# A change to a kernel

A Trainium2 kernel in Tile. Each change is traced through the code before it is run; then its result is given, and at the end why.

## The inputs

From the reference program:

~~~python
D_MODEL = 1024
BATCH = 1
SEQ = 1024
DEPTH = 1
GRID_W = 64
CTX_LEN = 256
D_HY = D_MODEL // 4
D_HG = D_MODEL // 2
D_FN = D_MODEL // 4
D_MIX = D_HY + D_HG + D_FN
HY_ORDER = 2
HY_SHORT_CONV = 3
HY_BANDS = 16
HY_EMB_DIM = 1 + 2 * HY_BANDS
HY_FILTER_HIDDEN = 64
HY_DECAY_TARGET = 1e-2
HY_FAST_DECAY_PCT = 0.3
HY_SLOW_DECAY_PCT = 1.5
D_HY_PROJ = (HY_ORDER + 1) * D_HY
HG_HEAD_DIM = 128
HG_HEADS = D_HG // HG_HEAD_DIM
HG_CHUNK = 64
HG_PROJ = 5 * D_HG
FN_GROUPS = 4
FN_GROUP_DIM = D_FN // FN_GROUPS
D_PROJ = D_HY_PROJ + HG_PROJ + D_FN
N_EXPERTS = 16
N_GROUPS = 4
EXPERTS_PER_GROUP = N_EXPERTS // N_GROUPS
TOP_K = 2
D_EXPERT = 512
N_MOD = 6
RMS_EPS = 1e-6
POS_BASE = 10000.0
kernel_name = "hybrid_hyena_hgrn2_fnet_moe_dit"
~~~

The reference program's inputs, by name, type and shape:

~~~text
x: float32 [1, 1024, 1024]
c: float32 [1, 1024]
ctx: float32 [1, 256, 1024]
c_ctx: float32 [1024]
ada_w: float32 [1, 1024, 6144]
ada_b: float32 [1, 6144]
norm1_g: float32 [1, 1024]
norm2_g: float32 [1, 1024]
w_in: float32 [1, 1024, 3584]
w_out: float32 [1, 1024, 1024]
hy_conv_w: float32 [1, 3, 768]
hy_conv_b: float32 [1, 768]
hy_filt_w1: float32 [1, 33, 64]
hy_filt_b1: float32 [1, 64]
hy_filt_w2: float32 [1, 64, 64]
hy_filt_b2: float32 [1, 64]
hy_filt_w3: float32 [1, 64, 1024]
hy_filt_freq: float32 [1, 64]
hy_bias: float32 [1, 2, 256]
hy_norm_g: float32 [1, 256]
hg_lower_bounds: float32 [1, 2, 512]
hg_norm_g: float32 [1, 512]
fn_w: float32 [1, 4, 64, 64]
fn_b: float32 [1, 256]
fn_norm_g: float32 [1, 256]
router_w: float32 [1024, 16]
router_b: float32 [16]
moe_w_gate: float32 [1, 16, 1024, 512]
moe_w_up: float32 [1, 16, 1024, 512]
moe_w_down: float32 [1, 16, 512, 1024]
final_norm_g: float32 [1024]
~~~

## The kernel

This version passes the check below. Parts that the changes do not touch are left out, as marked.

~~~python
import math
from contextlib import ExitStack
import numpy as np
import concourse.bass as bass
import concourse.tile as tile
from concourse import mybir
F32 = mybir.dt.float32
F32R = mybir.dt.float32r
I32 = mybir.dt.int32
U32 = mybir.dt.uint32
BF = mybir.dt.bfloat16
U8 = mybir.dt.uint8
AF = mybir.ActivationFunctionType
OP = mybir.AluOpType
PS = bass.MemoryType.PSUM
DR = bass.MemoryType.DRAM
P = 128
D = 1024
KD = D // P
H = P // 2
L = 1024
NT = L // P
LC = 256
EPS = 1e-6
NE = 16
# ... lines 26 to 37 left out
def hilo(a):
    a = np.asarray(a, np.float64)
    hi = round_hi(a.astype(np.float32))
    lo = round_hi((a - hi.astype(np.float64)).astype(np.float32))
# ... lines 42 to 113 left out
def begun(task):
    first = next(task)
    def rest():
        yield first
        yield from task
    return rest()
SEQ = [x for h in range(4) for x in (("k", h, 10 + h), ("k", h, 14 + h), ("q", h, 6 + h), ("g", h, 22 + h))]
def next_proj(ct=None):
    cts = [x[2] for x in SEQ]
# ... lines 123 to 132 stand in the diff
N2POOL = (1, 3, 5, 7)
N2LAST = 512
N2Q = lambda nc: nc.sync
class Weave:
    def __init__(self, tc):
        self.tc = tc
        self.clock = dict(pe=0.0, dve=0.0, act=0.0, pool=0.0, dma=0.0)
        self.done = {}
        self.ends = {}
    def load(self, name, us, at=0.0):
# ... lines 143 to 145 left out
    def start(self, t):
        kind, *x = t[2]
        if kind == "need":
            return -1.0 if x[0] in self.done else None
# ... lines 150 to 154 left out
    def step(self, t, s, live):
# ... lines 156 to 159 left out
        elif kind in ("v", "bg"):
            end = []
            for e, us in x[0].items():
                if us:
                    c[e] = max(c[e], t[1]) + us
                    end.append(c[e])
            end = max(end, default=t[1]) + LAT * len(end)
            if kind == "v":
                t[1] = end
            elif x[1]:
                self.ends[x[1]] = end + x[2]
# ... lines 171 to 184 left out
    def more(self, task, lead):
        if not lead:
            return next(task, None)
        with self.tc.high_priority(offset=lead):
# ... lines 189 to 193 left out
    def run(self, *tasks, lead=()):
        live = []
        at = max(self.clock[e] for e in ("pe", "dve", "act"))
        for self.n, g in enumerate(tasks):
            self.begin(g, at, live, self.n, lead[self.n] if lead else 0)
        while live:
            s, _, t = min((s, t[3], t) for t in live if (s := self.start(t)) is not None)
# ... lines 201 to 210 left out
class Kern:
# ... lines 212 to 214 left out
        self.io = io
# ... lines 216 to 220 left out
    def split(self, hi, lo, src, eng="act", leng="dve"):
        nc = self.nc
        if eng == "act":
            nc.scalar.activation(hi, src, AF.Copy)
        else:
            nc.vector.tensor_copy(hi, src)
        if leng == "dve":
            nc.vector.tensor_sub(lo, src, hi)
        else:
            nc.gpsimd.tensor_tensor(lo, src, hi, op=OP.subtract)
    def mm3(self, out, lh, ll, rh, rl, start, stop):
        nc = self.nc
        nc.tensor.matmul(out, lh, rh, start=start, stop=False)
        nc.tensor.matmul(out, lh, rl, start=False, stop=False)
        nc.tensor.matmul(out, ll, rh, start=False, stop=stop)
    def consts(self):
        nc, io, p = self.nc, self.io, self.pp
        self.ident = p.tile([P, P], F32, name="ident")
# ... lines 239 to 242 left out
        self.ones = self.onesr.bitcast(F32)
        nc.vector.tensor_scalar(self.onesr, self.ident, 0.0, 1.0, op0=OP.mult, op1=OP.add)
        self.half = p.tile([P, 1], F32, name="half")
# ... lines 246 to 254 left out
    def filters(self):
        tc = self.tc
        with tc.tile_pool(name="flo", bufs=1, side="right") as p:
# ... lines 258 to 261 left out
            with tc.tile_pool(name="mlp", bufs=1, side="right") as q:
                yield from self.filter_mlp(q, hh, hl, sdh, sdl)
            with tc.tile_pool(name="flt", bufs=1, side="right") as q:
# ... lines 265 to 267 left out
        nc, io = self.nc, self.io
# ... lines 269 to 311 left out
    def filter_spectra(self, p, o, hh, hl, sdh, sdl):
        nc, io = self.nc, self.io
# ... lines 314 to 359 left out
        for b in range(4):
            th, tl = self.conv_table("fw", b, behind=self.aws[1 + b][3][:, 0, :1] if o == 0 and b < 2 else None)
            half = []
            for par in range(2):
                ps = self.bank()
                for j in range(2):
# ... lines 366 to 369 left out
                    last = par == 1 and j == 1
# ... lines 371 to 386 left out
    def conv_table(self, kind, b, at=None, behind=None):
        nc, io = self.nc, self.io
# ... lines 389 to 398 left out
        nc, io, p = self.nc, self.io, self.pp
# ... lines 400 to 407 left out
        nc, io = self.nc, self.io
        ps = self.bank(name="adaps")
# ... lines 410 to 462 left out
        nc, io = self.nc, self.io
# ... lines 464 to 473 left out
    def rstd(self, pool, ss, d, name, eps=EPS, bufs=2):
        vec = self.nc.vector
        sh = list(ss.shape)
# ... lines 477 to 482 left out
        for _ in range(3):
# ... lines 484 to 496 left out
        xt = self.nrm.tile([P, D], F32, name="xt", bufs=8)
# ... lines 498 to 503 left out
        xs = []
# ... lines 505 to 512 left out
                xt = p.tile([P, D], F32, name="xt", bufs=2)
# ... lines 514 to 557 left out
        hi, lo = tiles()
        for xs, r, g0, gn in groups:
            yield from self.norm1_out(xs, r, g0, gn, hi, lo, which)
    def load_w(self, ct, leng="dve"):
        nc = self.nc
        raw = self.wp.tile([P, KD, P], F32, name="wraw", bufs=1)
        nc.sync.dma_start(raw, self.io["win"][ct])
        wh = self.wp.tile([P, KD, P], F32R, name="wh", bufs=2)
        wl = self.wp.tile([P, KD, P], F32R, name="wl", bufs=2)
        self.split(wh, wl, raw, leng=leng)
        return wh, wl
    def w_cost(self, ct, leng="dve"):
        return B(1.2 if leng == "dve" else 0.0, 1.0, 2.3 if leng == "pool" else 0.0, name=("w", ct), late=3.5)
    def next_w(self, ct, leng="dve"):
        if ct not in self.wq:
            self.wq[ct] = self.load_w(ct, leng)
    def proj(self, ct, after=None, leng="dve"):
# ... lines 575 to 579 left out
        wh, wl = self.wq.pop(ct)
# ... lines 581 to 592 left out
    def hyena_in(self, ct, after, pool, tag, leng="dve"):
# ... lines 594 to 611 left out
        for i, fn in enumerate((nc.vector.tensor_add, nc.vector.tensor_sub)):
# ... lines 613 to 630 left out
        r5 = p.tile([1, 256], F32, tag="be", name="r5", bufs=2)
# ... lines 632 to 717 left out
                be = p.tile([P, 256], F32, name="be", bufs=2)
# ... lines 719 to 727 left out
    def chan_rstd(self, pool, ys, d, tag="t4", eps=EPS):
# ... lines 729 to 792 left out
        nc, io, p = self.nc, self.io, self.fnp
# ... lines 794 to 813 left out
    def proj_out(self, cts, after=None):
# ... lines 815 to 824 left out
        nc, io, p = self.nc, self.io, self.fnp
# ... lines 826 to 835 left out
        tl = p.tile([P, 4, 2, 258], F32R, name="ftl")
# ... lines 837 to 860 left out
        ys = []
# ... lines 862 to 911 left out
        nc.scalar.activation(lf, lf, AF.Ln, scale=0.5, bias=self.half)
# ... lines 913 to 938 left out
    def ctx_states(self, p):
# ... lines 940 to 942 left out
        on = p.tile([P, LC], F32, name="on")
# ... lines 944 to 946 left out
        for h in range(4):
# ... lines 948 to 967 left out
            ex = p.tile([P, 2, LC], F32, name="ec", bufs=1)
# ... lines 969 to 972 left out
            ex = ex.rearrange("p d t -> p (d t)")
# ... lines 974 to 983 left out
        ps = self.bank(P, 2 * LC, name="kcps")
# ... lines 985 to 997 left out
    def hg_setup(self):
        nc, p, io = self.nc, self.hgv, self.io
# ... lines 1000 to 1007 left out
        zero = self.v[:, 0:2].rearrange("p a b -> p (a b)")
        nc.gpsimd.memset(zero, 0.0)
        nc.sync.dma_start(self.x1dr[2 * L :], zero)
    def head_in(self, heads):
        nc = self.nc
        vec = nc.vector
# ... lines 1014 to 1020 left out
        for kind, h, ct in SEQ:
            if h not in heads:
                continue
            after = next_proj(ct)
# ... lines 1025 to 1080 left out
    def forget(self, r, d, x, z, pool, flag):
        nc = self.nc
        vec = nc.vector
# ... lines 1084 to 1096 left out
        nc.scalar.activation(n, n, AF.Ln, scale=0.5, bias=self.half)
        yield V(3.6)
        vec.scalar_tensor_tensor(n, x, 0.0, n, op0=OP.min, op1=OP.add)
# ... lines 1100 to 1104 left out
        here, prev = (slice(1, P), slice(0, P - 1)) if d == 0 else (slice(0, P - 1), slice(1, P))
# ... lines 1106 to 1115 left out
    def head(self, h):
        nc, p = self.nc, self.hgp
        vec = nc.vector
        hs = slice(h * P, h * P + P)
        r = self.hd[h]
        nf, nb, bf, bb, q = r["n", 0], r["n", 1], r["b", 0], r["b", 1], r["q"]
# ... lines 1122 to 1126 left out
        def half(x, i, hh, f):
            return x[:, f * 512 : f * 512 + 512].rearrange("p (n two h) -> p n two h", two=2, h=hh)[:, :, i]
        def level_exp(hh, f):
# ... lines 1130 to 1133 left out
            ek, eq = ee[:, 0], ee[:, 1]
# ... lines 1135 to 1147 left out
        ex = []
        def more(n):
# ... lines 1150 to 1156 left out
        for d, (n, b, e) in enumerate(((nf, bf, 127), (nb, bb, 0))):
# ... lines 1158 to 1182 left out
            prev = None
            for c in range(NT) if d == 0 else range(NT - 1, -1, -1):
# ... lines 1185 to 1188 left out
                prev = c
# ... lines 1190 to 1194 left out
        for i, (hh, f) in enumerate(steps + [(0, 0), (0, 1)]):
            yield from more(i + 4)
            c0 = f * 512
            if hh:
                yield ("wait", ("ex", i))
                yield V(0.0 if hh in POOL_Q else 0.6, 0, 1.2 if hh in POOL_Q else 0.0)
                ek, eq = ex[i]
                level_ops(hh, f, eq)
            else:
                ek, eq = r["ks"][:, c0 : c0 + 512], q[:, c0 : c0 + 512]
# ... lines 1205 to 1282 left out
    def out_w(self, i, k):
# ... lines 1284 to 1286 left out
        for f in range(2):
            c = slice(f * 512, f * 512 + 512)
            raw = p.tile([P, 512], F32, name="woraw", bufs=2)
            nc.sync.dma_start(raw, self.io["wout"][k][:, c])
            nc.gpsimd.tensor_tensor(raw, raw, self.gate[:, c], op=OP.mult)
            self.split(h[:, c], l[:, c], raw)
        return h, l
    def out_y(self, ks, c):
        p = self.mxp
        raw = p.tile([P, 4, P], F32, name="yraw", bufs=2)
        n = 3 if ks[3] == 5 else 4
        for i in range(0, n, 2):
            m = min(2, n - i)
            self.nc.sync.dma_start(raw[:, i : i + m], self.ydr[ks[i] : ks[i] + m][:, :, c].rearrange("k p t -> p k t"))
        h = p.tile([P, 4, P], F32R, name="yoh", bufs=2)
        l = p.tile([P, 4, P], F32R, name="yol", bufs=2)
        self.split(h[:, :n], l[:, :n], raw[:, :n])
        if n == 3:
            self.split(h[:, 3], l[:, 3], self.y3[:, c])
        return h, l
    def mix(self, part):
        nc, p = self.nc, self.mxp
        ks = ((0, 1, 6, 7), (2, 3, 4, 5))[part]
        if part == 0:
            self.gate = self.bcast_row(p, self.mods[0:1, 0:D], "gate")
# ... lines 1312 to 1315 left out
        for i, k in enumerate(ks):
            yield B(1.2, 1.0, 2.5, name="wo")
            w.append(self.out_w(i, k))
        ys = []
        def ahead(t):
            ys.append(self.out_y(ks, slice(t * P, t * P + P)))
            if part == 0:
                x = p.tile([P, D], F32, name=f"xr{t}")
# ... lines 1324 to 1330 stand in the diff
            yield from self.norm2_setup()
        for t in range(NT):
            x = self.xr[t]
            for f in range(2):
                c = slice(f * 512, f * 512 + 512)
                ps = self.pbank(name="mxps")
                for i in range(4):
                    yield T(0.65)
                    self.mm3(ps, ys[t][0][:, i], ys[t][1][:, i], w[i][0][:, c], w[i][1][:, c], i == 0, i == 3)
# ... lines 1340 to 1347 left out
    def router_setup(self):
        yield ("need", "head0")
        nc, p, q = self.nc, self.pp, self.hgp
        vec = nc.vector
        rw = q.tile([P, KD, NE], F32, name="rw")
        nc.sync.dma_start(rw, self.io["rw"])
        ab = q.tile([P, 2, KD], F32, name="ab")
# ... lines 1355 to 1357 left out
        vec.scalar_tensor_tensor(ab[:, 1], ab[:, 1], 1.0, self.pcol("g2", 0, KD), op0=OP.add, op1=OP.mult)
        self.rwa = self.cs
        vec.tensor_tensor(self.rwa[:, :, :NE], rw, ab[:, 1, :, None].to_broadcast([P, KD, NE]), op=OP.mult)
        vec.tensor_tensor(rw, rw, ab[:, 0, :, None].to_broadcast([P, KD, NE]), op=OP.mult)
        yield T(1.6)
        ps = self.bank(P, NE, name="lbps")
        for k in range(KD):
            nc.tensor.matmul(ps, self.ones, rw[:, k], start=k == 0, stop=k == KD - 1)
        yield V(0.1)
        self.lb = p.tile([P, NE], F32, name="lb")
        vec.tensor_copy(self.lb, ps)
        self.four = p.tile([P, NE], F32, name="four")
# ... lines 1370 to 1373 left out
        nc, io, p, q = self.nc, self.io, self.mxp, self.nm
        def row(src, pool, tag, bufs=1):
# ... lines 1376 to 1383 left out
    def norm2(self, t, x):
        nc, p = self.nc, self.nm
        vec = nc.vector
# ... lines 1387 to 1389 left out
        rows = slice(t * P, t * P + P)
# ... lines 1391 to 1395 left out
        ht = p.tile([P, KD, P], F32, name="ht", bufs=2)
        for f in range(2):
            yield T(0.4)
            ps = self.bank(name="htps")
            for k in range(4):
                kk = 4 * f + k
# ... lines 1402 to 1426 left out
        ps = self.bank(P, P, name="lgps")
# ... lines 1428 to 1434 left out
        ps = self.bank(P, NE, name="lgps")
        nc.tensor.matmul(ps, lt, self.four, start=True, stop=True)
# ... lines 1437 to 1439 left out
    def route(self):
        nc = self.nc
        vec, p = nc.vector, self.rt
        X = mybir.AxisListType.X
        def tl(name, *sh, dt=F32, bufs=1):
            return p.tile([P, *sh], dt, name=name, bufs=bufs)
# ... lines 1446 to 1449 left out
        vec.tensor_reduce(mx, lg, axis=X, op=OP.max)
# ... lines 1451 to 1454 left out
        vec.tensor_reduce(sm, pr, axis=X, op=OP.add)
# ... lines 1456 to 1460 left out
        hi, lo = tl("hi", NT * 4, 2), tl("lo", NT * 4, 2)
        vec.tensor_tensor(hi, s4[:, :, 0::2], s4[:, :, 1::2], op=OP.max)
        vec.tensor_tensor(lo, s4[:, :, 0::2], s4[:, :, 1::2], op=OP.min)
        t1, t2, t3 = (tl(f"t{i}", NT * 4) for i in range(3))
        vec.tensor_tensor(t2, hi[:, :, 0], hi[:, :, 1], op=OP.min)
        vec.tensor_tensor(t3, lo[:, :, 0], lo[:, :, 1], op=OP.max)
        vec.tensor_tensor(t1, hi[:, :, 0], hi[:, :, 1], op=OP.max)
        vec.tensor_tensor(t2, t2, t3, op=OP.max)
        gs = tl("gs", NT, 4)
        vec.tensor_tensor(gs.rearrange("p t g -> p (t g)"), t1, t2, op=OP.add)
        def places(x):
            c = tl("c", NT, 4, 8, dt=BF)
            a, b = x[:, :, None, :].to_broadcast([P, NT, 4, 4]), x[:, :, :, None].to_broadcast([P, NT, 4, 4])
            vec.tensor_tensor(c[:, :, :, 4:], a, b, op=OP.is_equal)
            vec.tensor_tensor(c[:, :, :, :4], a, b, op=OP.is_gt)
            vec.tensor_tensor(c[:, :, :, 4:], c[:, :, :, 4:], self.low[:, None].to_broadcast([P, NT, 4, 4]), op=OP.mult)
            r = tl("r", NT, 4, bufs=2)
            vec.tensor_reduce(r, c, axis=X, op=OP.add)
            return r
        og = tl("og", NT, 4)
        vec.tensor_scalar(og, places(gs), 0.0, None, op0=OP.is_equal)
        vec.tensor_tensor(s4, s4, bc(og[:, :, :, None].rearrange("p t g j -> p (t g) j"), NT * 4, 4), op=OP.mult)
        sg = tl("sg", NT, 4)
        vec.tensor_reduce(sg, sel.rearrange("p t (g j) -> p t j g", j=4), axis=X, op=OP.add)
        m = tl("m", NE, NT)
        two = places(sg)
        vec.tensor_scalar(two, two, 2.0, None, op0=OP.is_lt)
        vec.tensor_tensor(
            m.rearrange("p (g j) t -> p t g j", j=4),
            two[:, :, None, :].to_broadcast([P, NT, 4, 4]),
            og[:, :, :, None].to_broadcast([P, NT, 4, 4]),
# ... lines 1492 to 1494 left out
        pt = self.bank(P, NE * NT, name="totps")
        nc.tensor.matmul(pt, self.ones, mm, start=True, stop=True)
        pw = self.bank(P, NE * NT, name="rankps")
        nc.tensor.matmul(pw, self.tri, mm, start=True, stop=True)
        ex = tl("ex", NE * NT)
        vec.tensor_tensor_scan(ex, self.mt, pt, 0.0, op0=OP.mult, op1=OP.add)
# ... lines 1501 to 1507 stand in the diff
        w = p.tile([P, NE, NT], F32, tag="sel", name="w")
        vec.tensor_tensor(w, self.prob.rearrange("p t e -> p e t"), self.chosen, op=OP.mult)
        tot = p.tile([P, NT], F32, name="tot")
        vec.tensor_reduce(tot, w.rearrange("p e t -> p t e"), axis=mybir.AxisListType.X, op=OP.add)
        vec.reciprocal(tot, tot)
        vec.tensor_tensor(w, w, tot[:, None, :].to_broadcast([P, NE, NT]), op=OP.mult)
        tg = self.tg
        for i in range(3):
            vec.tensor_copy(tg[:, :, :, 2 + i], w)
            if i < 2:
                vec.tensor_tensor(w, w, tg[:, :, :, 2 + i], op=OP.subtract)
    def route_setup(self):
        nc, p = self.nc, self.rp
        self.rb = p.tile([P, NE], F32, name="rb")
        nc.sync.dma_start(self.rb, self.io["rb"].to_broadcast([P, NE]))
        self.tri = p.tile([P, P], F32, name="tri")
        nc.sync.dma_start(self.tri, self.io["tri"])
        self.low = p.tile([P, 4, 4], BF, name="low")
        nc.gpsimd.memset(self.low, 0.0)
        for j in range(1, 4):
            nc.gpsimd.memset(self.low[:, j, :j], 1.0)
        self.mt = p.tile([P, NE * NT], F32, name="mt")
# ... lines 1530 to 1787 stand in the diff
    def final_norm(self, xs, junk, pool=()):
        nc, p = self.nc, self.mp
        ss = p.tile([P, 2], F32, name="fss", bufs=2)[:, : len(xs)]
        for i, x in enumerate(xs):
            nc.scalar.activation(junk[i], x, AF.Square, accum_out=ss[:, i : i + 1])
        r = self.rstd(p, ss, D, "nf")
        for i, x in enumerate(xs):
            if i in pool:
                nc.scalar.activation(x, x, AF.Copy, scale=r[:, i : i + 1])
                nc.gpsimd.tensor_tensor(x, x, self.fg, op=OP.mult)
            else:
                nc.vector.scalar_tensor_tensor(x, x, r[:, i : i + 1], self.fg, op0=OP.mult, op1=OP.mult)
    def final(self, xs, t):
        xs = xs[t : t + 2]
        self.final_norm(xs, [self.xg[2]] * 2, (1,) if t < 6 else ())
        for i, x in enumerate(xs):
            self.nc.sync.dma_start(self.io["out"][(t + i) * P : (t + i + 1) * P], x)
def body(tc, io):
    nc = tc.nc
    with ExitStack() as ctx:
        def pool(name, side=None, es=ctx, **kw):
            return es.enter_context(tc.tile_pool(name=name, bufs=1, side=side, **kw))
        K = Kern(tc, io)
        W = K.weave = Weave(tc)
        K.side = "right"
        K.pp = pool("pp")
        K.small = pool("small")
        mps = ExitStack()
        K.psc = mps.enter_context(tc.tile_pool(name="psc", bufs=4, space=PS))
        K.psp = mps.enter_context(tc.tile_pool(name="psp", bufs=4, space=PS))
        dr = ctx.enter_context(tc.tile_pool(name="dr", bufs=1, space=DR))
        K.kdr = dr.tile([2, 4, P, 1024], F32, name="kdr")
        K.xdr = dr.tile([L, D], F32, name="xdr")
        K.x1dr = dr.tile([2 * L + P, D], F32, name="x1dr")
        K.h2dr = dr.tile([L, D], F32, name="h2dr")
        K.udr = dr.tile([6, P, L], F32, name="udr")
        K.zdr = dr.tile([28, P, L], F32, name="zdr")
        K.zout = set()
        K.ydr = dr.tile([KD, P, L], F32, name="ydr")
        K.mods = dr.tile([1, 4 * D], F32, name="mods")
        K.wq, K.zq = {}, {}
# ... lines 1829 to 1831 left out
        K.hx = hx
        early, tabs, wu = ExitStack(), ExitStack(), ExitStack()
        K.nrm = pool("nrm", es=early)
        K.adap = pool("adap", es=early)
        K.tabp = pool("tab", "right", tabs)
        K.alt = K.tabp.tile([1, 512], F32R, name="alt")
# ... lines 1838 to 1840 left out
        K.aws, K.xts = [], []
# ... lines 1842 to 1849 left out
        K.lg = K.small.tile([P, NT, NE], F32, name="lg")
# ... lines 1851 to 1865 left out
        K.t4 = 4
# ... lines 1867 to 1874 left out
        K.hgv = pool("hgv", "right", right)
        K.hg_setup()
        with ExitStack() as es:
# ... lines 1878 to 1884 left out
            K.hch = cx.tile([P, KD, LC], F32R, name="hch")
            K.hcl = cx.tile([P, KD, LC], F32R, name="hcl")
# ... lines 1887 to 1899 left out
        heads, fn = ExitStack(), ExitStack()
        K.hgs = [pool(f"hg{i}", "right", heads) for i in range(2)]
        K.ptp = pool("pt", "right", heads)
        K.fnp = pool("fnp", "right", fn)
        K.hd = [{} for h in range(4)]
        K.t4 = 2
        def open_heads():
            fn.close()
            K.hgp = pool("hgp", "right", heads)
            K.t4 = 4
        mx, rt, n2, es, mp = ExitStack(), ExitStack(), ExitStack(), ExitStack(), ExitStack()
        def open_mix():
            left.close()
            K.mxp = pool("mx", es=mx)
        def open_moe():
            heads.close()
            right.close()
# ... lines 1917 to 1923 stand in the diff
            yield from K.head_in(range(4))
            yield ("call", open_mix)
            yield from K.mix(0)
        def outs():
            yield from K.fnet()
            yield ("call", open_heads)
            yield from K.heads()
# ... lines 1931 to 1937 stand in the diff
        with es:
            K.mp = pool("mp", es=mp)
            K.moe_setup()
            mps.close()
            K.psm = es.enter_context(tc.tile_pool(name="psm", bufs=1, space=PS))
            K.moe()
            mp.close()
            rt.close()
def lay_out(i):
# ... lines 1947 to 1969 left out
    gate, up = (f[n][0].reshape(NE, 4, 2, P, 2, 256) for n in ("moe_w_gate", "moe_w_up"))
    return dict(
        ident=np.eye(P, dtype=np.float32),
        tri=np.triu(np.ones((P, P), np.float32)) - 1,
# ... lines 1974 to 1991 left out
        gu=c(np.stack([gate, up], 5).transpose(0, 4, 1, 3, 2, 5, 6).reshape(NE, KD, P, D)),
        dn=f["moe_w_down"][0].reshape(NE, 4, P, D),
# ... lines 1994 to 2000 left out
    arrays, io = {}, {}
# ... lines 2002 to 2004 left out
        io[name] = nc.dram_tensor(f"in_{name}_dram", a.shape, mybir.dt.from_np(a.dtype), kind="ExternalInput").ap()
# ... lines 2006 to 2010 left out
~~~

## The check

Each version is built for the chip and then run in the instruction-level simulator with its race detector on. The run must end, and the outputs must be finite and agree with the reference within bounds. A version can fail by a data race, a semaphore race, a deadlock, NaN or inf, wrong values, a read of memory that it has not written, or a refusal by the build. The simulator fills memory that was never written with NaN and refuses most reads of bytes that still belong to an earlier tile. Tile gives a tile its slot at its first write; tiles of one tag take their slots in the order in which the code first writes them, while other ready work may be reordered; a deadlock over slots is found when the kernel is built.

## Change 1, to the kernel above

~~~diff
--- before.py
+++ after.py
@@ -123,10 +123,11 @@
     rest = cts[cts.index(ct) + 1 :] if ct is not None else cts
     return next((x for x in rest if not any(x in l for l in LATER)), None)
 LAT = 0.25
-NR = 19
-NH = 15
-AHEAD = 3
-POOLW = (8, 9, 10)
+ENGINES = [mybir.EngineType[x] for x in ("PE", "Activation", "DVE", "Pool", "SP")]
+NR = 15
+NS = 10
+AHEAD = 8
+POOLW = (1, 4, 7, 10)
 RAWN = (0, 2, 4, 5, 6, 7, 8, 9, 10)
 LEAD = 0
 XAT = (3, 7, 11, 15)
@@ -1324,7 +1325,7 @@
                 nc.sync.dma_start(x, self.xdr[t * P : t * P + P])
                 self.xr.append(x)
             else:
-                self.raw_load(*range(RAWN[t], RAWN[t + 1]))
+                self.loads(RAWN[t + 1])
         yield ("wait", "wo")
         ahead(0)
         if part:
@@ -1501,7 +1502,7 @@
         rm = self.rm.rearrange("p e t -> p (e t)")
         vec.tensor_tensor(rm, ex, pw, op=OP.add)
         vec.tensor_tensor(rm, rm, mm, op=OP.mult)
-        vec.tensor_copy(self.cnt, ex.rearrange("p (e t) -> p e t", t=NT)[0:1, :, NT - 1])
+        self.ex = ex
         self.chosen, self.prob = m, pr
     def route_w(self):
         vec, p = self.nc.vector, self.rt
@@ -1530,258 +1531,267 @@
         nc.gpsimd.memset(self.mt, 1.0)
         nc.gpsimd.memset(self.mt[:, ::NT], 0.0)
         self.rm = p.tile([P, NE, NT], F32, name="rm")
-        self.cnt = p.tile([1, NE], I32, name="cnt")
+        self.mask = p.tile([P, NE, NE], BF, name="mask")
+        self.off = p.tile([P, NE], F32, name="off")
+        self.ek = p.tile([1, NE], I32, name="ek")
+        self.nx = p.tile([1, 1], I32, name="nx")
         self.tg = p.tile([P, NE, NT, 5], BF, name="tg")
         it = dict(allow_small_or_imprecise_dtypes=True)
         nc.gpsimd.iota(self.tg[:, :, :, 0], pattern=[[0, NE], [0, NT]], base=0, channel_multiplier=1, **it)
         nc.gpsimd.iota(self.tg[:, :, :, 1], pattern=[[0, NE], [1, NT]], base=-16, channel_multiplier=0, **it)
-        self.iota = p.tile([P, 2 * P], BF, name="iota")
-        nc.gpsimd.iota(self.iota, pattern=[[1, 2 * P]], base=1, channel_multiplier=0, **it)
-    def slots(self, rm, b, n):
-        pm = self.pm[:, :, b * P : b * P + n]
-        for t in range(NT):
-            self.nc.vector.tensor_scalar(pm[:, t], self.iota[:, b * P : b * P + n], rm[:, t : t + 1], None, op0=OP.is_equal)
-        return pm
-    def pick(self, e, pm, out, what=(0, 5)):
+        self.iota = p.tile([P, P], BF, name="iota")
+        nc.gpsimd.iota(self.iota, pattern=[[1, P]], base=1, channel_multiplier=0, **it)
+    def work_list(self):
+        nc, p = self.nc, self.rt
+        vec, X = nc.vector, mybir.AxisListType.X
+        it = dict(allow_small_or_imprecise_dtypes=True)
+        def tl(name, *sh, dt=F32):
+            return p.tile([P, *sh], dt, name=name)
+        n = self.ex.rearrange("p (e t) -> p e t", t=NT)[:, :, NT - 1]
+        j7, kk = tl("j7", 7), tl("kk", NE)
+        nc.gpsimd.iota(j7, pattern=[[P, 7]], base=P, channel_multiplier=0, **it)
+        nc.gpsimd.iota(kk, pattern=[[1, NE]], base=0, channel_multiplier=0, **it)
+        c = tl("wc", NE, 7, dt=BF)
+        vec.tensor_tensor(c, n[:, :, None].to_broadcast([P, NE, 7]), j7[:, None, :].to_broadcast([P, NE, 7]), op=OP.is_gt)
+        nb, cum, prev = tl("nb", NE), tl("cum", NE), tl("prev", NE)
+        vec.tensor_reduce(nb, c, axis=X, op=OP.add)
+        vec.tensor_tensor_scan(cum, self.ones[:, :NE], nb, 0.0, op0=OP.mult, op1=OP.add)
+        vec.tensor_tensor(prev, cum, nb, op=OP.subtract)
+        a = tl("wa", NE, NE, dt=BF)
+        vec.tensor_tensor(a, cum[:, None, :].to_broadcast([P, NE, NE]), kk[:, :, None].to_broadcast([P, NE, NE]), op=OP.is_gt)
+        r = tl("wr", NE)
+        vec.tensor_reduce(r, a[:, :, : NE - 1], axis=X, op=OP.add)
+        vec.tensor_scalar(self.ek, r[0:1], -1.0, NE - 1.0, op0=OP.mult, op1=OP.add)
+        vec.tensor_copy(self.nx, cum[0:1, NE - 1 :])
+        vec.memset(a[:, :, NE - 1 :], 1.0)
+        m = self.mask
+        vec.tensor_copy(m[:, :, 0], a[:, :, 0])
+        vec.tensor_tensor(m[:, :, 1:], a[:, :, 1:], a[:, :, : NE - 1], op=OP.subtract)
+        vec.tensor_tensor(a, m, prev[:, None, :].to_broadcast([P, NE, NE]), op=OP.mult)
+        vec.tensor_reduce(r, a, axis=X, op=OP.add)
+        off = self.off
+        vec.scalar_tensor_tensor(off, kk, 1.0, r, op0=OP.add, op1=OP.subtract)
+        vec.tensor_tensor(r, kk, cum[:, NE - 1 :].to_broadcast([P, NE]), op=OP.is_lt)
+        vec.scalar_tensor_tensor(off, off, -float(P), r, op0=OP.mult, op1=OP.mult)
+    def slots(self, rm):
+        sh = [P, NT, P]
+        self.nc.vector.tensor_tensor(self.pm, self.iota[:, None, :].to_broadcast(sh), rm[:, :, None].to_broadcast(sh), op=OP.is_equal)
+    def item_slots(self, w):
+        vec, p, X = self.nc.vector, self.mp, mybir.AxisListType.X
+        if w < NE - 1:
+            self.slots(self.rm[:, w])
+            return self.tg[:, w]
+        k = w - NE + 1
+        m = self.mask[:, k]
+        t = p.tile([P, NE, NT], F32, name="rmt")
+        vec.tensor_tensor(t, self.rm, m[:, :, None].to_broadcast([P, NE, NT]), op=OP.mult)
+        r = p.tile([P, NT], F32, name="rmk")
+        vec.tensor_reduce(r, t.rearrange("p e t -> p t e"), axis=X, op=OP.add)
+        vec.tensor_scalar(r, r, self.off[:, k : k + 1], None, op0=OP.add)
+        self.slots(r)
+        t = p.tile([P, NE, NT, 3], BF, name="tgt")
+        vec.tensor_tensor(t, self.tg[:, :, :, 2:], m[:, :, None, None].to_broadcast([P, NE, NT, 3]), op=OP.mult)
+        g = self.tgk
+        with self.nc.allow_low_precision("one of the terms is not zero"):
+            vec.tensor_reduce(g[:, :, 2:], t.rearrange("p e t c -> p t c e"), axis=X, op=OP.add)
+        return g
+    def pick(self, tg, out, what=(0, 5)):
         nc, p = self.nc, self.mp
         vec = nc.vector
-        nb = pm.shape[-1] // P
         lo, hi = what
-        w = hi - lo
-        ps = self.mbank(nb * w, "pkps")
-        for b in range(nb):
-            for c in range(NT):
-                nc.tensor.matmul(
-                    ps[:, w * b : w * b + w], pm[:, c, b * P : b * P + P], self.tg[:, e, c, lo:hi], start=c == 0, stop=c == NT - 1
-                )
-        s = p.tile([P, 2, 5], F32, name="pks", bufs=1)[:, :nb, lo:hi]
-        vec.tensor_copy(s, ps.rearrange("p (b i) -> p b i", i=w))
-        ix, dx, gw = (x[:, :nb] for x in out)
+        ps = self.mbank(hi - lo, "pkps")
+        for c in range(NT):
+            nc.tensor.matmul(ps, self.pm[:, c], tg[:, c, lo:hi], start=c == 0, stop=c == NT - 1)
+        s = p.tile([P, 5], F32, name="pks")[:, lo:hi]
+        vec.tensor_copy(s, ps)
+        ix, dx, gw = out
         if lo == 0:
-            t = p.tile([P, 2], F32, name="pkt", bufs=2)[:, :nb]
-            u = p.tile([P, 2], F32, name="pku", bufs=1)[:, :nb]
-            vec.scalar_tensor_tensor(t, s[:, :, 1], 128.0, s[:, :, 0], op0=OP.mult, op1=OP.add)
+            t = p.tile([P, 1], F32, name="pkt", bufs=2)
+            u = p.tile([P, 1], F32, name="pku")
+            vec.scalar_tensor_tensor(t, s[:, 1:2], 128.0, s[:, 0:1], op0=OP.mult, op1=OP.add)
             vec.tensor_scalar(ix, t, 2048.0, None, op0=OP.add)
-            vec.scalar_tensor_tensor(u, t, 0.0, self.spare.to_broadcast([P, nb]), op0=OP.is_ge, op1=OP.mult)
+            vec.scalar_tensor_tensor(u, t, 0.0, self.spare, op0=OP.is_ge, op1=OP.mult)
             vec.scalar_tensor_tensor(dx, t, 2048.0, u, op0=OP.add, op1=OP.add)
         if hi == 5:
-            vec.tensor_tensor(gw, s[:, :, 2 - lo], s[:, :, 3 - lo], op=OP.add)
-            vec.tensor_tensor(gw, gw, s[:, :, 4 - lo], op=OP.add)
+            vec.tensor_tensor(gw, s[:, 2 - lo : 3 - lo], s[:, 3 - lo : 4 - lo], op=OP.add)
+            vec.tensor_tensor(gw, gw, s[:, 4 - lo : 5 - lo], op=OP.add)
     def gather(self, g, ix, src=None):
         self.nc.gpsimd.indirect_dma_start(
             out=self.xg[g], out_offset=None, in_=self.h2dr if src is None else src, in_offset=bass.IndirectOffsetOnAxis(ap=ix, axis=0), bounds_check=L - 1, oob_is_err=False
         )
     def mbank(self, n, name):
         return self.psm.tile([P, 512], F32, tag="misc", name=name, bufs=2)[:, :n]
-    def moe_x(self, g, b, f):
+    def moe_x(self, b, f):
         nc = self.nc
         ps = self.mbank(512, "xtps")
         for k in range(4):
             kk = 4 * f + k
-            nc.tensor.transpose(ps[:, k * P : k * P + P], self.xg[g][:, kk * P : kk * P + P], self.ident)
+            nc.tensor.transpose(ps[:, k * P : k * P + P], self.xg[b][:, kk * P : kk * P + P], self.ident)
         w = self.xt[b][:, 4 * f : 4 * f + 4].rearrange("p k i (t a) -> p k i a t", a=2)
         self.split(w[:, :, 0], w[:, :, 1], ps.rearrange("p (k a t) -> p k a t", k=4, a=2))
-    def raw_load(self, *pieces):
+    def value(self, x, engines, top):
+        _, (n,) = self.nc.values_load_multi_w_load_instructions(x, engines=engines, min_val=0, max_val=top)
+        return n
+    def loads(self, end):
         nc, io = self.nc, self.io
-        for g in pieces:
-            e, i = divmod(g, 12)
-            if e < NE:
-                self.raw[g] = raw = self.mw.tile([P, D], F32, tag="w", name="raw", bufs=NR)
-                nc.sync.dma_start(raw, io["gu"][e, i] if i < 8 else io["dn"][e, i - 8])
-    def piece(self, g):
-        h = self.mp.tile([P, D], F32R, name="whi", bufs=NH)
-        l = self.mw.tile([P, D], F32R, tag="w", name="wlo", bufs=NR)
-        self.split(h, l, self.raw.pop(g), leng="pool" if g % 12 in POOLW else "dve")
-        self.parts[g] = h, l
+        while self.loaded < end:
+            w, i = divmod(self.loaded, 12)
+            if w < NE - 1:
+                gu, dn = io["gu"][w], io["dn"][w]
+            else:
+                k = w - NE + 1
+                if k not in self.which:
+                    self.which[k] = self.value(self.ek[0:1, k : k + 1], [mybir.EngineType.SP], NE - 1)
+                gu, dn = (io[x][bass.ds(self.which[k], 1)].rearrange("e i p d -> (e i) p d") for x in ("gu", "dn"))
+            nc.sync.dma_start(self.raw[self.loaded % NR], gu[i] if i < 8 else dn[i - 8])
+            self.loaded += 1
     def pieces(self, end):
-        while self.done < min(end, 12 * NE):
-            self.piece(self.done)
+        while self.done < end:
+            g = self.done
+            self.split(*self.parts[g % NS], self.raw[g % NR], leng="pool" if g % 12 in POOLW else "dve")
             self.done += 1
-    def step_w(self, e, i):
-        j, f = (i // 2, i % 2) if i < 16 else (8 + i % 4, (i - 16) // 4)
-        g, c = 12 * e + j, slice(f * 512, f * 512 + 512)
-        h, l = self.parts[g]
-        return h[:, c], l[:, c]
-    def moe_block(self, e, b, idx, half, extra, stream, end):
+            self.loads(min(g + 1 + NR, self.cap))
+    def item(self, w, end=False, hint=None):
         nc, p, io = self.nc, self.mp, self.io
-        rows, dest, gate = idx
-        r = H if half else P
-        xt, ht = self.xt[b], self.ht[:, b]
-        def weights(i):
-            if stream:
-                j = i // 2 if i < 16 else 8 + i % 4
-                self.pieces(12 * e + j + 1 + AHEAD)
-            return self.step_w(e, i)
-        def do(place):
-            for fn in extra.get(place, ()):
-                fn()
-        def product(out, x, w, start, stop):
-            if half:
-                for i, y in enumerate(w):
-                    nc.tensor.matmul(out, x[0], y, start=start and i == 0, stop=stop and i == 1)
-            else:
-                self.mm3(out, *x, *w, start, stop)
-        def whole(ps, s):
-            nc.scalar.activation(s, ps[H:], AF.Copy)
-            nc.vector.tensor_add(s, s, ps[:H])
-            return s
+        rows, dest, gate = self.pk[w % 3]
+        xt, ht = self.xt[w % 2], self.ht
+        follow = not end
+        more = follow and w + 2 < 2 * NE - 1
+        self.cap = 12 * (w + 1) if end else max(12 * (NE - 1), 12 * (w + 2))
+        if end:
+            xs = self.final_load(12 * w + 12)
         hid = {}
-        do("start")
+        def weights(j):
+            self.pieces(min(12 * w + j + 1 + AHEAD, self.cap))
+            return self.parts[(12 * w + j) % NS]
         def chain(h, z):
-            if half:
-                z = whole(z, p.tile([H, 512], F32, name="hsum"))
-            sg = p.tile([P, 256], F32, name="sgm", bufs=2)[:r]
+            sg = p.tile([P, 256], F32, name="sgm")
             nc.scalar.activation(sg, z[:, :256], AF.Silu)
-            hm = p.tile([P, 256], F32, name="hm", bufs=2)[:r]
+            hm = p.tile([P, 256], F32, name="hm")
             nc.vector.tensor_mul(hm, sg, z[:, 256:])
             hid[h] = hm
         def turn(h):
             ps = self.mbank(256, "hmps")
             for c in range(2):
-                nc.tensor.transpose(ps[:, c * P : c * P + r], hid[h][:, c * P : c * P + P], self.ident[:r, :r])
-            w = ht[:, 2 * h : 2 * h + 2]
-            z = ps.rearrange("p (c t) -> p c t", c=2)
-            if half:
-                self.split(w[:, :, 0, :H], w[:, :, 0, H:], z[:, :, :H])
-            else:
-                w = w.rearrange("p c i (a t) -> p c i t a", a=2)
-                self.split(w[:, :, 0], w[:, :, 1], z.rearrange("p c (t a) -> p c t a", a=2))
+                nc.tensor.transpose(ps[:, c * P : c * P + P], hid[h][:, c * P : c * P + P], self.ident)
+            x = ht[:, 2 * h : 2 * h + 2].rearrange("p c i (a t) -> p c i t a", a=2)
+            self.split(x[:, :, 0], x[:, :, 1], ps.rearrange("p (c t a) -> p c t a", c=2, a=2))
         for h in range(2):
             gu = self.psm.tile([P, 512], F32, tag="gu", name="gups", bufs=4)
-            for k in range(KD):
-                w = weights(8 * h + k)
-                x = xt[:, k]
-                if half:
-                    x = [x.rearrange("p i (t a) -> p (i t) a", a=2)[:, :, 0]]
-                else:
-                    x = [x[:, 0], x[:, 1]]
-                product(gu, x, w, k == 0, k == KD - 1)
-                if h == 1 and k == 3:
+            for j in range(4):
+                wh, wl = weights(4 * h + j)
+                for i in range(2):
+                    k, c = 2 * j + i, slice(i * 512, i * 512 + 512)
+                    self.mm3(gu, xt[:, k, 0], xt[:, k, 1], wh[:, c], wl[:, c], k == 0, k == KD - 1)
+                if h == 1 and j == 1:
                     turn(0)
             chain(h, gu)
-            do(f"half{h}")
             if end and h == 0:
-                self.gather(b, rows, self.x1dr[:L])
+                self.gather(w % 2, rows, self.x1dr[:L])
+            if more and h == 0:
+                tg = self.item_slots(w + 2)
+            if hint:
+                self.tc.mark_branch_hint_location(*hint, engines=ENGINES)
+                hint = None
+        ps = [self.psm.tile([P, 512], F32, tag="dn", name="dnps", bufs=2) for f in range(2)]
+        for k in range(4):
+            wh, wl = weights(8 + k)
+            for f in range(2):
+                c = slice(f * 512, f * 512 + 512)
+                self.mm3(ps[f], ht[:, k, 0], ht[:, k, 1], wh[:, c], wl[:, c], k == 0, k == 3)
+            if k == 1:
+                if follow:
+                    self.moe_x((w + 1) % 2, 0)
+                turn(1)
+                if follow:
+                    self.moe_x((w + 1) % 2, 1)
+                if more:
+                    self.pick(tg, self.pk[(w + 2) % 3])
+            if end:
+                self.final(xs, 2 * k)
         ys = p.tile([P, D], F32, name="ym", bufs=2)
         for f in range(2):
             c = slice(f * 512, f * 512 + 512)
-            ps = self.psm.tile([P, 512], F32, tag="dn", name="dnps", bufs=2)
-            for k in range(4):
-                w = weights(16 + 4 * f + k)
-                x = ht[:, k]
-                product(ps, [x[:, 0]] if half else [x[:, 0], x[:, 1]], w, k == 0, k == 3)
-                if f == 0 and k == 1:
-                    turn(1)
-                do(f"down{4 * f + k}")
-            y = ys[:r, c]
+            y = ys[:, c]
             if end:
-                nc.vector.scalar_tensor_tensor(y, ps, gate, self.m5[:, c], op0=OP.mult, op1=OP.mult)
-                nc.vector.tensor_add(y, y, self.xg[b][:, c])
+                nc.vector.scalar_tensor_tensor(y, ps[f], gate, self.m5[:, c], op0=OP.mult, op1=OP.mult)
+                nc.vector.tensor_add(y, y, self.xg[w % 2][:, c])
             else:
-                z = whole(ps, y) if half else ps
-                nc.scalar.activation(y, z, AF.Identity, scale=gate[:r])
-                nc.gpsimd.tensor_tensor(y, y, self.m5[:r, c], op=OP.mult)
+                nc.scalar.activation(y, ps[f], AF.Identity, scale=gate)
+                nc.gpsimd.tensor_tensor(y, y, self.m5[:, c], op=OP.mult)
         if end:
-            self.final_norm([ys], [self.xg[b]])
+            self.final_norm([ys], [self.xg[w % 2]])
             nc.gpsimd.indirect_dma_start(
                 out=io["out"], out_offset=bass.IndirectOffsetOnAxis(ap=rows, axis=0), in_=ys, in_offset=None, bounds_check=L - 1, oob_is_err=False
             )
-        else:
-            nc.gpsimd.indirect_dma_start(
-                out=self.x1dr,
-                out_offset=bass.IndirectOffsetOnAxis(ap=dest[:r], axis=0),
-                in_=ys[:r],
-                in_offset=None,
-                bounds_check=2 * L + P - 1,
-                oob_is_err=True,
-                compute_op=OP.add,
-            )
+            return
+        if more:
+            self.gather(w % 2, self.pk[(w + 2) % 3][0])
+        nc.gpsimd.indirect_dma_start(
+            out=self.x1dr,
+            out_offset=bass.IndirectOffsetOnAxis(ap=dest, axis=0),
+            in_=ys,
+            in_offset=None,
+            bounds_check=2 * L + P - 1,
+            oob_is_err=True,
+            compute_op=OP.add,
+        )
     def moe_setup(self):
         nc, p = self.nc, self.mp
-        self.rmn = p.tile([P, NT], F32, name="rmn")
-        self.ht = p.tile([P, 2, 4, 2, P], F32R, name="ht")
-        self.pm = p.tile([P, NT, 2 * P], BF, name="pm")
+        self.parts = [[p.tile([P, D], F32R, name=f"w{q}{i}") for q in ("hi", "lo")] for i in range(NS)]
+        self.ht = p.tile([P, 4, 2, P], F32R, name="ht")
+        self.pm = p.tile([P, NT, P], BF, name="pm")
         self.xg = [p.tile([P, D], F32, name=f"xg{b}") for b in range(2)] + [self.y3]
         self.xt = [p.tile([P, KD, 2, P], F32R, name=f"x{b}") for b in range(2)]
         for x in self.xg[:2]:
             nc.scalar.activation(x.rearrange("p (k t) -> p k t", t=P), self.ones[:, None].to_broadcast([P, KD, P]), AF.Copy, scale=0.0)
-        for x in self.xg[2:]:
-            nc.gpsimd.memset(x, 0.0)
         self.spare = p.tile([P, 1], F32, name="spare")
         nc.gpsimd.iota(self.spare, pattern=[[0, 1]], base=0, channel_multiplier=1, allow_small_or_imprecise_dtypes=True)
         self.m5 = p.tile([P, D], F32, name="m5")
         self.fg = p.tile([P, D], F32, name="fg")
+        self.tgk = p.tile([P, NT, 5], BF, name="tgk")
+        nc.gpsimd.tensor_copy(self.tgk[:, :, :2], self.tg[:, 0, :, :2])
         self.pk = [
-            (p.tile([P, 2], I32, name=f"ix{i}"), p.tile([P, 2], I32, name=f"dx{i}"), p.tile([P, 2], F32, name=f"gw{i}"))
-            for i in range(4)
+            (p.tile([P, 1], I32, name=f"ix{i}"), p.tile([P, 1], I32, name=f"dx{i}"), p.tile([P, 1], F32, name=f"gw{i}"))
+            for i in range(3)
         ]
-    def count(self, e):
-        _, (n,) = self.nc.values_load_multi_w_load_instructions(self.cnt[0:1, e : e + 1], min_val=0, max_val=L)
-        return n
     def moe(self):
-        nc, tc = self.nc, self.tc
-        pk, rm = self.pk, self.rm
-        def cols(q, b):
-            return [x[:, b : b + 1] for x in q]
-        for b in range(2):
-            self.pick(0, self.slots(rm[:, 0], b, P), cols(pk[0], b), (0, 2))
-            self.gather(b, pk[0][0][:, b : b + 1])
+        nc, pk = self.nc, self.pk
+        self.pick(self.item_slots(0), pk[0], (0, 2))
+        self.gather(0, pk[0][0])
         self.route_w()
-        self.pick(0, self.pm, pk[0], (2, 5))
-        self.pick(1, self.slots(rm[:, 1], 0, 2 * P), pk[1])
+        self.pick(self.tg[:, 0], pk[0], (2, 5))
+        self.pick(self.item_slots(1), pk[1])
+        self.gather(1, pk[1][0])
+        self.cap = 12 * NE
         self.pieces(AHEAD)
         for f in range(2):
-            self.moe_x(0, 0, f)
-        self.gather(0, pk[1][0][:, 0:1])
+            self.moe_x(0, f)
         for t, row in ((self.m5, self.mods[0:1, 3 * D : 4 * D]), (self.fg, self.io["fg"])):
             nc.gpsimd.tensor_copy(t[:, :1], self.xg[1][:, :1])
             nc.sync.dma_start(t, row.to_broadcast([P, D]))
-        n = self.count(0)
-        for e in range(NE):
-            end = e == NE - 1
-            if end:
-                xs = self.final_load()
-            extra = {}
-            here = pk[e % 3]
-            if e:
-                extra["start"] = [lambda: self.gather(1, here[0][:, 1:2])]
-            if e + 2 < NE:
-                nxt = pk[(e + 2) % 3]
-                extra["down0"] = [lambda: self.slots(rm[:, e + 2], 0, 2 * P)]
-                extra["down4"] = [lambda: self.pick(e + 2, self.pm, nxt), lambda: self.gather(0, nxt[0][:, 0:1])]
-            if not end:
-                for f in range(2):
-                    extra[f"down{2 + f}"] = [lambda f=f: self.moe_x(0, 0, f)]
-            else:
-                for t in range(0, NT, 2):
-                    extra[f"down{4 + t // 2}"] = [lambda t=t: self.final(xs, t)]
-            self.moe_block(e, 0, cols(here, 0), False, extra, True, end)
-            after = None if end else self.count(e + 1)
-            self.moe_more(e, 1, n, cols(here, 1), end)
-            if not end:
-                self.raw_load(*range(12 * e + 18, 12 * e + 30))
-            n = after
-    def moe_more(self, e, j, n, idx, end):
-        tc = self.tc
-        with tc.If(n > P * j):
-            extra = {}
-            if j < 7:
-                nxt = [x[:, j % 2 : j % 2 + 1] for x in self.pk[3]]
-                def bring():
-                    vec = self.nc.vector
-                    vec.tensor_scalar(self.rmn, self.rm[:, e], -float(P * (j + 1)), None, op0=OP.add)
-                    self.pick(e, self.slots(self.rmn, 0, P), nxt)
-                    self.gather(1, nxt[0])
-                extra["half0"] = [bring]
-            for f in range(2):
-                self.moe_x(1, 1, f)
-            self.moe_block(e, 1, idx, False, extra, False, end)
-            if j < 7:
-                self.moe_more(e, j + 1, n, nxt, end)
-    def final_load(self):
+        for w in range(NE - 1):
+            if w == 1:
+                self.work_list()
+            if w == NE - 3:
+                self.n = self.value(self.nx, mybir.ALL_ENGINES, NE - 1)
+            self.item(w, hint=("list0", self.n < 1) if w == NE - 2 else None)
+        self.rest(0)
+    def rest(self, k):
+        w = NE - 1 + k
+        if k == NE - 1:
+            return self.item(w, True)
+        with self.tc.If(self.n < k + 1, label=f"list{k}") as last:
+            kept = dict(self.which), self.done, self.loaded
+            self.item(w, True)
+            self.which, self.done, self.loaded = kept
+        with last.Else():
+            self.item(w, hint=(f"list{k + 1}", self.n < k + 2) if k < NE - 2 else None)
+            self.rest(k + 1)
+    def final_load(self, g):
         xs = []
         for t in range(NT):
-            x = self.mw.tile([P, D], F32, tag="w", name="xs", bufs=NR) if t < 6 else self.mp.tile([P, D], F32, tag="whi", name="xs", bufs=NH)
+            x = self.raw[(g + t) % NR]
             self.nc.sync.dma_start(x, self.x1dr[t * P : t * P + P])
             xs.append(x)
         return xs
@@ -1917,7 +1927,8 @@
             K.rp = pool("rp", "right", es)
             K.route_setup()
             K.mw = pool("mw", "right", es)
-            K.raw, K.parts, K.done = {}, {}, 0
+            K.raw = [K.mw.tile([P, D], F32, name=f"raw{i}") for i in range(NR)]
+            K.which, K.done, K.loaded = {}, 0, 0
             K.rt = pool("rt", "right", rt)
             K.nm = pool("nm", "right", n2)
         def ins():
@@ -1931,7 +1942,7 @@
             yield ("call", open_moe)
             yield from K.mix(1)
         W.run(outs(), ins(), K.router_setup())
-        K.raw_load(*range(RAWN[NT], 18))
+        K.loads(NR)
         K.route()
         n2.close()
         mx.close()
~~~

### Trace

1. The diff, in order.
   - Constants: `NR` 15, `NS` 10, `AHEAD` 8, new `POOLW`.
   - `mix` calls `self.loads`.
   - `route` keeps `self.ex`.
   - `route_setup` adds `mask`, `off`, `ek`, `nx` and shrinks `iota` to 128.
   - `work_list` is new, in pool `rt`. `slots` and `pick` are rewritten and `item_slots` is added, with `pm` one block wide.
   - `loads`/`pieces` use fixed tiles `raw[15]` and `parts[10]`.
   - `item` replaces `moe_block`, opens two `dn` banks at once, and has one `ht`.
   - `moe`/`rest` nest If/Else. `final_load` reuses `raw`. `body` creates `raw`.

2. Work list arithmetic. `tri` is triu minus 1, so `pw` is minus the later tokens and `rm` is a 1-based rank. `ex[..., NT-1]` is the expert's count, equal on all partitions. `nb` counts j in 128..896 with n > j, which is the extra blocks. Can `cum[15]` exceed 15? There are 2048 choices over at least two experts, so the sum of floor((n-1)/128) is at most 2046/128, giving 15. That fits `max_val` NE-1 and `rest(15)`.

3. Mask. `a[k,e] = cum[e] > k`; `r` over e<15 is 15-e, so `ek = 15 - r = e`. Column 15 is then set to 1, so k at or past the total picks expert 15. The mask differences are one-hot. `r` becomes `prev[e]` (at most 15, exact in BF). `off = -128*(k+1-prev)` for k < total, else 0. Example: nb=(2,0,1,...). k=0 gives expert 0, -128; k=1 gives expert 0, -256; k=2 gives prev 2, expert 2, -128. For k = total the offset is 0, which is expert 15's first block. Correct.

4. Slots. An unchosen token has `rm` 0, and 0 plus a nonpositive offset never meets `iota` 1..128. Ranks above 128 miss as well. `tgk[:, :, :2]` is copied from `tg` in `moe_setup`, after the iotas. Columns 2: are written by the reduce, which reads `tg[..., 2:]` written in `route_w`. `item_slots(15)` first comes at w=13, long after. The reduce to BF stands under `allow_low_precision`, and one term is nonzero, so the stored weight is exact. The other BF outputs are products or comparisons.

5. `pick` with (0,2) then (2,5): `s` is sliced from `lo`, so `2 - lo` is 2 or 0, which is right. `pm` still holds expert 0 at the second call, since `item_slots(1)` comes after. One `misc` bank holds the five columns.

6. Raw ring. `mix` and `body` load 0..14. At piece g, the split reads `raw[g % 15]` and only then `loads(g+16)` writes piece g+15 into that slot, a WAR on a named tile that the framework orders. w=0, j=0: pieces(9) reads 8, loads 23. w=13: cap 180, done 176, loaded 180. w=14: pieces(177) does g=176, then loads up to min(192,192), with `which[0]` read for k=0. Slots of 180..191 held 165..176, all split. For w≥15, done at the start is 12w+8 and loaded 12w+12; piece 12w+8 exists. Is anything split before it is loaded? No: an item w that is not the end stops at 12w+20 while cap is at least 12w+24, and an end item stops at its cap 12w+12, which is already loaded.

7. Parts ring. At (w,j), pieces 12w+j..12w+j+8 live in nine of ten slots. The new one overwrites the slot of 12w+j-2, whose matmuls were issued earlier. For g%12 in `POOLW`, GpSimd subtracts SBUF from SBUF, which is legal.

8. `final_load(12w+12)`. Pending raws are 12w+8..11, and xs take 12w+12..19. Twelve consecutive indices are distinct mod 15, so no unsplit weight is overwritten. The reads of `x1dr` follow the previous item's scatter in code order. The end item's cap 12(w+1) equals loaded, so no load overwrites xs.

9. X buffers. Item w multiplies `xt[w%2]`, transposes `xg[(w+1)%2]`, and gathers item w+2 into `xg[w%2]`, whose transposes were in item w-1. `pk[(w+2)%3]` differs from `pk[w%3]` and `pk[(w+1)%3]`. The start: `gather(0)`, `gather(1)`, `moe_x(0,f)`; item 0 transposes `xg[1]`. The last: w=28 prepares 30, inside the 16 columns of `mask`. Empty slots give index 2048, skipped, and `xg[:2]` begins at zero, so no NaN. The removed memset of `xg[2]` (`y3`): it now serves only as the Square output in `final`, written and not read. Harmless.

10. Weights. Old step i=8h+k used piece 4h+k//2, half k%2; new k=2j+i gives the same. `down` uses 8+k with half f. The (a t)/(t a) permutation of `moe_x` is undone in `turn` as before.

11. PSUM. `gu` 4, `dn` 2, `misc` 2 make 8 banks. The two `dn` groups stand in separate banks, so one `start` cannot clear the other's bits; the Trainium skill's PSUM page limits that clear to the one bank. `misc` tiles are each evacuated at once. `hm` with one slot: chain(1) writes after `turn(0)` is issued at h=1, j=1; the next item's chain(0) follows `turn(1)`. No slot cycle. `ht` is single; `turn(0)` waits for the prior item's down products.

12. Space. Weights: 60+80=140 KiB against 76+60=136, up 4. `ht` is down 4, `pm` 2, `sgm`/`hm` 2, `iota` 0.25. New small tiles: rmt 0.5, tgt 0.75, mask 0.5, work list about 1.1, others 0.3. Net about -1 KiB. During mix the `mw` pool is 16 KiB smaller.

13. Control. Item 15+k is last when n = k, and `If(self.n < k + 1)` inside n≥k is exactly that. `kept` is restored before Else, so Else sees pieces as they stood. `which[k]` is loaded in item w-1, in an enclosing scope; the end branch needs none. Labels list0..list14 have hints from w=14 and k=0..13. Else directly follows its If. `nx` and `ek` are written at w=1; `nx` is read at w=13 and `ek` from w=14 on; `rt` is open until after `moe`. Each nested level adds one SP register value, up to 16; the register limit is not printed, nor are the `label`, hint and `ALL_ENGINES` interfaces.

14. Output. Scatters to `x1dr` precede the end's gather; dense `out` writes are issued in `final` before the end scatter to `out`, and the end scatter covers expert 15's first block only; its extra blocks have already accumulated.

15. Weighing. No fault was found. The riskiest new access is the reuse of `raw` by `final_load` and across If/Else; it is closed by `self.cap = 12 * (w + 1) if end ...` and `kept`. Remaining doubt lies in builder behaviour over nested scopes and registers. The forecast is a pass.

Verdict before the run: it passes the check (chance of passing: 78 in 100).

### Result

The version passed the check. It also gave the right result on a Trainium2 chip.

## Why change 1 passed

A near version deadlocked:

~~~text
DeadlockException: Deadlock detected!
Tile whi_11821 (needed by I-11823, InstActivation from kernel.py::225) is waiting for a slot of tag 'whi' (without tag= or offset=, a tile's tag is its name) of pool 'mp' (bufs=10); all of that tag's slots are held by whi_11305, whi_11315, whi_11330, whi_11340, whi_11356, whi_11366, whi_11414, whi_11424, whi_11796, whi_11806.
If the tiles on a line above must be live at the same time, raise bufs= for their tag or give some of them another tag.
  line 2019, in kernel: with tile.TileContext(nc) as tc:
~~~

From that version to this one (the hunks that bear on the fault; 2 others are left out):

~~~diff
--- before.py
+++ after.py
@@ -1644,13 +1644,10 @@
                     self.which[k] = self.value(self.ek[0:1, k : k + 1], [mybir.EngineType.SP], NE - 1)
                 gu, dn = (io[x][bass.ds(self.which[k], 1)].rearrange("e i p d -> (e i) p d") for x in ("gu", "dn"))
-            self.raw[self.loaded] = raw = self.mw.tile([P, D], F32, name="raw", bufs=NR)
-            nc.sync.dma_start(raw, gu[i] if i < 8 else dn[i - 8])
+            nc.sync.dma_start(self.raw[self.loaded % NR], gu[i] if i < 8 else dn[i - 8])
             self.loaded += 1
     def pieces(self, end):
         while self.done < end:
             g = self.done
-            h, l = (self.mp.tile([P, D], F32R, name=f"w{q}", bufs=NS) for q in ("hi", "lo"))
-            self.split(h, l, self.raw.pop(g), leng="pool" if g % 12 in POOLW else "dve")
-            self.parts[g] = h, l
+            self.split(*self.parts[g % NS], self.raw[g % NR], leng="pool" if g % 12 in POOLW else "dve")
             self.done += 1
             self.loads(min(g + 1 + NR, self.cap))
@@ -1663,9 +1660,9 @@
         self.cap = 12 * (w + 1) if end else max(12 * (NE - 1), 12 * (w + 2))
         if end:
-            xs = self.final_load()
+            xs = self.final_load(12 * w + 12)
         hid = {}
         def weights(j):
             self.pieces(min(12 * w + j + 1 + AHEAD, self.cap))
-            return self.parts.pop(12 * w + j)
+            return self.parts[(12 * w + j) % NS]
         def chain(h, z):
             sg = p.tile([P, 256], F32, name="sgm")
@@ -1742,4 +1739,5 @@
     def moe_setup(self):
         nc, p = self.nc, self.mp
+        self.parts = [[p.tile([P, D], F32R, name=f"w{q}{i}") for q in ("hi", "lo")] for i in range(NS)]
         self.ht = p.tile([P, 4, 2, P], F32R, name="ht")
         self.pm = p.tile([P, NT, P], BF, name="pm")
@@ -1785,14 +1783,14 @@
             return self.item(w, True)
         with self.tc.If(self.n < k + 1, label=f"list{k}") as last:
-            kept = dict(self.raw), dict(self.parts), dict(self.which), self.done, self.loaded
+            kept = dict(self.which), self.done, self.loaded
             self.item(w, True)
-            self.raw, self.parts, self.which, self.done, self.loaded = kept
+            self.which, self.done, self.loaded = kept
         with last.Else():
             self.item(w, hint=(f"list{k + 1}", self.n < k + 2) if k < NE - 2 else None)
             self.rest(k + 1)
-    def final_load(self):
+    def final_load(self, g):
         xs = []
         for t in range(NT):
-            x = self.mw.tile([P, D], F32, tag="raw", name="xs", bufs=NR)
+            x = self.raw[(g + t) % NR]
             self.nc.sync.dma_start(x, self.x1dr[t * P : t * P + P])
             xs.append(x)
~~~

The riskiest place is the weight ring across `with self.tc.If(...)` and `with last.Else()`. Both branches start from the same eight split pieces, 12w to 12w+7, made before the If.

The near version made each piece a fresh tile of tag `whi` with `bufs=NS`, which is 10. In the Else, `item(w)` goes on past piece 12w+11: j=4 and j=5 ask for pieces 12w+12 and 12w+13, and j=6 asks for 12w+14. The restored `kept` lets the Else, traced later, read the eight old tiles again, so they stay live through the If, and the message shows all eight still held in the Else. Eight plus two fill the ten slots, and the eleventh tile, 12w+14, finds none, since 12w+12 and 12w+13 are read only by the next item. The message fits: eight holders from `whi_11305` to `whi_11424`, then `whi_11796` and `whi_11806`, with `whi_11821` waiting, in the spacing of j=4, j=5 and j=6 (`turn(0)` stands between the last two). Mapping these ids to pieces is likely; the message names tag and slots, not branches.

This version creates the buffers once in `moe_setup`, `self.parts = [[p.tile(...` for `NS` entries, and indexes them with `g % NS`. A new piece is then an ordered overwrite of a standing tile and asks for no slot. Overwriting in the If does not hurt the Else, since one branch runs and `self.which, self.done, self.loaded = kept` resets the counters. The rule, that a tile made before the If and read both in it and in its Else keeps its slot through both, comes from the message and these lines.

The trace in hindsight. Steps 6 to 8 decided it: fixed slots, nine of ten live, and xs in raw slots clear of pending pieces. Step 13 added the reset by `kept`. The trace covered the overwrites but not slot lifetime across the two branches, which is what broke the near version; step 15 credits `self.cap` and `kept`, while the fixed `parts` and `raw` tiles are the larger protection.

Step 4 is false in "The other BF outputs are products or comparisons": `self.mask` also comes from a `tensor_copy` and an `OP.subtract`; its values are 0 or 1, so exact.

The pass settles step 13's doubt, left to unprinted builder rules, that the build accepts the labels, hints and up to 16 `which` values. Which branches ran is not shown.

To carry over. When rotating tiles made before an If are read in both the If and its Else, count them as held throughout both and add, for each branch, the tiles it creates that must be live at the same time, those kept for the next If included; compare the sum with `bufs`, or check that the buffers are fixed tiles with their counters restored.
